# A change to a kernel

A Trainium2 kernel in raw Bass. Each change is traced through the code before it is run; then its result is given, and at the end why.

## The inputs

From the reference program:

~~~python
D_MODEL = 1024
BATCH = 1
SEQ = 512
DEPTH = 2
N_CONV_LAYERS = DEPTH // 2
N_ATTN_LAYERS = DEPTH - N_CONV_LAYERS
CONV_WIDTH = 31
HEAD_DIM = 64
N_Q_HEADS = D_MODEL // HEAD_DIM
N_KV_HEADS = 4
GQA_GROUP = N_Q_HEADS // N_KV_HEADS
WINDOW = 128
ROPE_THETA = 10000.0
N_EXPERTS = 16
N_GROUPS = 4
EXPERTS_PER_GROUP = N_EXPERTS // N_GROUPS
TOP_K = 2
D_EXPERT = D_MODEL // 2
EXPERT_BLOCK = 256
LN_EPS = 1e-5
NEG_INF = -1e30
DEEPNORM_ALPHA = (2.0 * DEPTH) ** 0.25
DEEPNORM_BETA = (8.0 * DEPTH) ** -0.25
kernel_name = "yoco_conformer_swa_sink_grouped_moe"
_drawn_inputs = setup_inputs
def setup_inputs(seed: int = 0) -> dict:
    key = jax.random.key(seed)
    ks = iter(jax.random.split(key, 32))
    f32 = jnp.float32
    def nrm(shape, scale):
        return jax.random.normal(next(ks), shape, f32) * scale
    D, E, F = D_MODEL, N_EXPERTS, D_EXPERT
    nA, nB = N_CONV_LAYERS, N_ATTN_LAYERS
    kvd = N_KV_HEADS * HEAD_DIM
    inp = {}
    inp['x'] = jax.random.normal(next(ks), (BATCH, SEQ, D), f32)
    inp['positions'] = jnp.broadcast_to(jnp.arange(SEQ, dtype=jnp.int32), (BATCH, SEQ))
    inp['conv_w1'] = nrm((nA, D, 2 * D), D ** -0.5)
    inp['conv_b1'] = nrm((nA, 2 * D), 0.02)
    inp['conv_dw'] = nrm((nA, CONV_WIDTH, D), CONV_WIDTH ** -0.5)
    inp['conv_dwb'] = nrm((nA, D), 0.02)
    inp['conv_ln_g'] = 1.0 + nrm((nA, D), 0.02)
    inp['conv_ln_b'] = nrm((nA, D), 0.02)
    inp['conv_w2'] = nrm((nA, D, D), D ** -0.5 * DEEPNORM_BETA)
    inp['conv_b2'] = nrm((nA, D), 0.02)
    inp['kv_w'] = jnp.concatenate([nrm((D, kvd), D ** -0.5),
                                   nrm((D, kvd), D ** -0.5 * DEEPNORM_BETA)], axis=1)
    inp['kv_b'] = nrm((2 * kvd,), 0.02)
    inp['attn_wq'] = nrm((nB, D, N_Q_HEADS * HEAD_DIM), D ** -0.5)
    inp['attn_bq'] = nrm((nB, N_Q_HEADS * HEAD_DIM), 0.02)
    inp['attn_sinks'] = nrm((nB, N_Q_HEADS), 1.0)
    inp['attn_wo'] = nrm((nB, N_Q_HEADS * HEAD_DIM, D), D ** -0.5 * DEEPNORM_BETA)
    inp['attn_bo'] = nrm((nB, D), 0.02)
    inp['router_w'] = nrm((D, E), D ** -0.5)
    inp['router_b'] = nrm((E,), 0.01)
    inp['moe_w_gate'] = nrm((DEPTH, E, D, F), D ** -0.5)
    inp['moe_w_up'] = nrm((DEPTH, E, D, F), D ** -0.5)
    inp['moe_w_down'] = nrm((DEPTH, E, F, D), F ** -0.5 * DEEPNORM_BETA)
    inp['ln_g'] = 1.0 + nrm((DEPTH, 2, D), 0.02)
    inp['ln_b'] = nrm((DEPTH, 2, D), 0.02)
    return inp
def setup_inputs(seed=0):
    import zlib
    import numpy as np
    out = dict(_drawn_inputs(seed))
    spreads = {}
    factors = {'conv_b1': 3.088,
     'conv_ln_g': 2.805,
     'conv_ln_b': 4.327,
     'kv_b': 3.937,
     'attn_bq': 44.364,
     'attn_sinks': 8.0}
    for name, (base, spread) in spreads.items():
        noise = np.random.default_rng([zlib.crc32(name.encode()), seed]).standard_normal(out[name].shape)
        drawn = base * np.exp(spread * noise) if base else spread * noise
        out[name] = __import__('jax').numpy.asarray(drawn.astype(out[name].dtype))
    for name, factor in factors.items():
        out[name] = (out[name] * factor).astype(out[name].dtype)
    return out
~~~

## The kernel

This version passes the check below. Parts that the changes do not touch are left out, as marked.

~~~python
import math
from contextlib import ExitStack
import concourse.bass as bass
from concourse import mybir
F32 = mybir.dt.float32
BF16 = mybir.dt.bfloat16
I32 = mybir.dt.int32
U32 = mybir.dt.uint32
ALU = mybir.AluOpType
ACT = mybir.ActivationFunctionType
AX = mybir.AxisListType
P = 128
D = 1024
S = 512
T = S // P
KD = D // P
CW = 31
HD = 64
HH = HD // 2
NQ = D // HD
NKV = 4
GQ = NQ // NKV
KVD = NKV * HD
E = 16
NG = 4
EPG = E // NG
F = D // 2
DEPTH = 2
CAP = 64
NBLK = S // CAP
QUADS = 4
QROWS = P // QUADS
DVE_TILES = 5
SHIFTS = 4
GRP = P // SHIFTS
ROUNDS = 8
REPW = S + SHIFTS * (ROUNDS - 1)
ALPHA = (2.0 * DEPTH) ** 0.25
EPS = 1e-5
NEG = -1e30
THETA = 10000.0
NLN = 5 * T
PB1, PDWB, PGAM, PBET, NPRM = 0, 16, 24, 32, 40
TWO_PI = 2.0 * math.pi
def two_pi_parts():
    parts, rest = [], TWO_PI
    for bits in (6, 15, 24):
        part = math.floor(rest * 2.0 ** bits) / 2.0 ** bits
        parts.append(part)
        rest -= part
    return parts + [rest]
MAGIC = 1.5 * 2 ** 23
def trunk(nc, x_in, positions, conv_w1, conv_b1, conv_dw, conv_dwb, conv_ln_g, conv_ln_b,
# ... lines 54 to 56 left out
    out_rows = out.rearrange("a (t p) d -> p (a t) d", p=P)
    xs_dram = nc.dram_tensor("xs_dram", [E * S, D], F32).ap()
    xs_tiles = xs_dram.rearrange("(n h c) (q d) -> q c n h d", h=2, c=QROWS, q=QUADS)
    xs_halves = xs_dram.rearrange("(i p n) (h d) -> i p (n h) d", i=2, p=P, h=2)
    with ExitStack() as ctx:
        def sb(name, shape, dt=F32):
            return ctx.enter_context(nc.sbuf_tensor(name, shape, dt))
        def sem(name):
            return ctx.enter_context(nc.semaphore(name))
        wring = sb("wring", [P, 6, KD * F])
        x_sb = sb("x_sb", [P, T, D])
        arena = sb("arena", [P, 14592])
        rows = sb("rows", [P, 2 * D + KVD * 2])
        lnrow = sb("lnrow", [P, 2, 2, D])
        prm = sb("prm", [NPRM, P])
        prmT = sb("prmT", [P, NPRM])
        dwT = sb("dwT", [P, KD, 32])
        rw = sb("rw", [P, KD, E])
        ident = sb("ident", [P, P])
        upper = sb("upper", [P, P], BF16)
        ones = sb("ones", [P, P], BF16)
        mask = sb("mask", [P, 2 * P])
        rbrow = sb("rbrow", [P, E])
        sinkb = sb("sinkb", [P, NQ])
        pos_i = sb("pos_i", [T, P], I32)
        pos_f = sb("pos_f", [T, P])
        posT = sb("posT", [P, T])
        invf = sb("invf", [P, HH])
        cosb = sb("cosb", [P, T, HH])
        sinb = sb("sinb", [P, T, HH])
        ramp4 = sb("ramp4", [P, NG])
        ramp16 = sb("ramp16", [P, E])
        tbase = sb("tbase", [P, E])
        thr = sb("thr", [P, NBLK - 1])
        half = sb("half", [P, 1])
        mv = sb("mv", [P, NLN, 2])
        vareps = sb("vareps", [P, NLN])
        rstd = sb("rstd", [P, NLN])
        bns = sb("bns", [P, 2, 6])
        zero = sb("zero", [P, 512])
        aff = sb("aff", [P, T, E])
        sel, seln, r1 = (sb(name, [P, E]) for name in ("sel", "seln", "r1"))
        r2, r3 = (sb(name, [P, 2, E]) for name in ("r2", "r3"))
        gs = sb("gs", [P, 5, NG])
        gsm = sb("gsm", [P, 2])
        onehot = sb("onehot", [P, 2, T, E])
        gatev = sb("gatev", [P, 2, T])
        gsum = sb("gsum", [P, T])
        gate_w = sb("gate_w", [P, 2, T])
        mask_b = sb("mask_b", [P, T, E], BF16)
        placef = sb("placef", [P, 2])
        place_i = sb("place_i", [P, 2, T], U32)
        cntf = sb("cntf", [P, 2, E])
        extra = sb("extra", [1, DEPTH, E], I32)
        exs = sb("exs", [P, 2, NQ])
        negm = sb("negm", [P, NQ])
        mxs = sb("mxs", [P, NQ])
        den = sb("den", [P, NQ])
        rden = sb("rden", [P, NQ])
        resrow, bqrow = (rows[:, i * D:(i + 1) * D] for i in range(2))
        rope_w = bqrow[:, 0:4 * T * HH].rearrange("p (a n) -> p a n", a=4)
        kvrow = rows[:, 2 * D:2 * D + 2 * KVD]
        def view(at, *shape):
            n = math.prod(shape)
            v = arena[:, at:at + n]
            if len(shape) == 2:
                v = v.rearrange("p (a b) -> p a b", a=shape[0])
            if len(shape) == 3:
                v = v.rearrange("p (a b c) -> p a b c", a=shape[0], b=shape[1])
            return v
        PADW = REPW + SHIFTS
        xT = view(0, KD, S)
        hpad = view(4096, KD, PADW)
        cv = view(4096 + KD * PADW, KD, S)
        hc = [view(0 + i * D, KD, P) for i in range(2)]
        ntok = [view(2048 + i * D, D) for i in range(2)]
        odd = view(13568, S)
        AT = 4096 + KD * PADW + KD * S
        sgm = [view(AT + i * S, S) for i in range(2)]
        xTt = view(13568, KD, P)
        dw_r = view(AT, D)[0:CW, :]
        dw_a = view(14080, SHIFTS, GRP)[0:ROUNDS * SHIFTS * (KD - DVE_TILES)]
        wrep = view(14208, P)[:, 0:ROUNDS * SHIFTS * (KD - DVE_TILES)]
        fold = view(14336, GRP)
        q_sb = view(0, D // 2)
        k_sb = view(512, KVD)
        tk = [view(768 + i * P, P) for i in range(2)]
        qr = view(1024, NQ, HD)
        kr = view(2048, NKV, 2, HD)
        tq = [view(2560 + i * 256, 256) for i in range(2)]
        kT = view(3072, NKV, S)
        v_sb = view(5120, T, KVD)
        qT = [view(6144 + i * D, KD, P) for i in range(2)]
        pr = [view(8192 + i * D, GQ, 2 * P) for i in range(2)]
        PT = view(10240, KD, P)
        oT = [view(11264 + i * D, KD, P) for i in range(2)]
        RING = 8
        EARLY, LATE = 4096, 4096 + KD * PADW
        xg = [view(i * S, 2, D // QUADS) for i in range(3)]
        xgT = [view(3 * S + i * S, KD, CAP) for i in range(3)]
        ysb = [view(6 * S, S), view(7 * S, S), zero[:, :]]
        sg = [view(AT + i * 256, 256) for i in range(3)]
        hh = [view(AT + 768 + i * 256, 256) for i in range(3)]
        hT = [view(AT + 1536, 2, P), view(AT + 1792, 2, P), view(8192, 2, P)]
        slots = [wring[:, i, :] for i in range(6)] + [view(EARLY, KD * F), view(LATE, KD * F)]
        ring_order = [[0, 1, 2, 3, 6, 7, 4, 5], [5, 0, 1, 2, 3, 4, 6, 7]]
        yg_slots = [(6, 7), (5, 0)]
        yg = [[[slots[pair[t // 2]][:, (2 * (t % 2) + j) * D:(2 * (t % 2) + j + 1) * D] for j in range(2)]
               for t in range(T)] for pair in yg_slots]
        cmp7 = view(AT, E, NBLK - 1)
        KEPT = (E - 2, E - 1)
        spare = lnrow[:, 0, :, :]
        diag = spare[:, 0, :].rearrange("p (j t n) -> p j t n", j=2, t=T)
        hits = spare[:, 1, :].rearrange("p (j t n) -> p j t n", j=2, t=T)
        picks = resrow.rearrange("p (t i d n) -> p t i d n", t=T, i=2, d=2)
        picksT = bqrow.rearrange("p (i n) -> p i n", i=2)
        rows_kept = kvrow[:, P:2 * P]
        place_f, hit, gate_far = (kvrow[:, 2 * P + 8 * i:2 * P + 8 * i + 8].rearrange("p (j t) -> p j t", j=2)
                                  for i in range(3))
        ps = ctx.enter_context(nc.psum_tensor("ps", [P, 8, 512], F32))
        s_x = [sem(f"s_x{t}") for t in range(T)]
        s_small = sem("s_small")
        s_rows = sem("s_rows")
        s_rows1 = sem("s_rows1")
        s_rows2 = sem("s_rows2")
        s_pool0 = sem("s_pool0")
        s_pc = sem("s_pc")
        s_dc = sem("s_dc")
        s_xinit = sem("s_xinit")
        s_prT = sem("s_prT")
        s_prC = sem("s_prC")
        s_x0T = sem("s_x0T")
        s_xTd = sem("s_xTd")
        s_w1 = [sem(f"s_w1_{c}") for c in range(KD)]
        s_w2 = [sem(f"s_w2_{i}") for i in range(2)]
        s_g1 = sem("s_g1")
        s_sgm = sem("s_sgm")
        s_glu = sem("s_glu")
        s_tap = sem("s_tap")
        s_dwzero = sem("s_dwzero")
        s_dwload = sem("s_dwload")
        s_wdw = sem("s_wdw")
        s_rep = [sem(f"s_rep{i}") for i in range(KD - DVE_TILES)]
        s_pec = sem("s_pec")
        s_pecv = sem("s_pecv")
        s_b2 = sem("s_b2")
        s_At = sem("s_At")
        s_mv = sem("s_mv")
        s_rs = sem("s_rs")
        s_nt = sem("s_nt")
        s_Bt = sem("s_Bt")
        s_hc = sem("s_hc")
        s_C = sem("s_C")
        s_cadd = sem("s_cadd")
        s_ln = sem("s_ln")
        s_Dt = sem("s_Dt")
        s_xTt = sem("s_xTt")
        s_lg = sem("s_lg")
        s_aff = sem("s_aff")
        s_mask = sem("s_mask")
        s_rank = sem("s_rank")
        s_rankc = sem("s_rankc")
        s_place = sem("s_place")
        s_extra = sem("s_extra")
        s_scat = sem("s_scat")
        s_ring = [sem(f"s_ring{i}") for i in range(RING)]
        s_xg = [sem(f"s_xg{i}") for i in range(2)]
        s_xgT = sem("s_xgT")
        s_gate = sem("s_gate")
        s_gud = sem("s_gud")
        s_sg = sem("s_sg")
        s_up = sem("s_up")
        s_h = sem("s_h")
        s_ht = sem("s_ht")
        s_hTc = sem("s_hTc")
        s_dn = sem("s_dn")
        s_yc = sem("s_yc")
        s_y = [sem(f"s_y{i}") for i in range(2)]
        s_oxg = sem("s_oxg")
        s_oxgT = sem("s_oxgT")
        s_ogate = sem("s_ogate")
        s_osg = sem("s_osg")
        s_oup = sem("s_oup")
        s_oh = sem("s_oh")
        s_oht = sem("s_oht")
        s_ohTc = sem("s_ohTc")
        s_od = sem("s_od")
        s_oyc = sem("s_oyc")
        s_oy = sem("s_oy")
        s_yg = [sem(f"s_yg{t}") for t in range(T)]
        s_xal = sem("s_xal")
        s_y0g = sem("s_y0g")
        s_cmb = sem("s_cmb")
        s_kept = sem("s_kept")
        s_picks = sem("s_picks")
        s_picksT = sem("s_picksT")
        s_picked = sem("s_picked")
        s_diag = sem("s_diag")
        s_sum = sem("s_sum")
        s_rope = sem("s_rope")
        s_sin = sem("s_sin")
        s_ropeT = sem("s_ropeT")
        s_wkv = sem("s_wkv")
        s_wq = [sem(f"s_wq{i}") for i in range(2)]
        s_wo = [sem(f"s_wo{i}") for i in range(2)]
        bank_full = [sem(f"bank_full{i}") for i in range(3)]
        bank_read = [sem(f"bank_read{i}") for i in range(3)]
        s_kr = sem("s_kr")
        s_qr = sem("s_qr")
        s_S = sem("s_S")
        s_ss = sem("s_ss")
        s_negm = sem("s_negm")
# ... lines 269 to 278 left out
        w2_src = conv_w2[0].rearrange("(j p) n -> p j n", p=P)
        kv_src = kv_w.rearrange("(p k) n -> p k n", k=KD)
        wq_src = attn_wq[0].rearrange("(p k) n -> p k n", k=KD)
        wo_src = attn_wo[0].rearrange("(k p) n -> p k n", p=P)
        gate_src = moe_w_gate.rearrange("l e (p k) f -> p (l e) (k f)", k=KD)
        up_src = moe_w_up.rearrange("l e (p k) f -> p (l e) (k f)", k=KD)
        down_src = moe_w_down.rearrange("l e (h p j) n -> p (l e) h (j n)", h=2, p=P)
        def fillers(t):
            plan = [("Xa Xb", "KV R"), ("Q0", "W0"), ("Q1", "KT"), ("QTa W1", "QTb Da Db E")]
            lag = {"X": 1, "K": 1, "Q": 1, "W": -1, "D": -2, "E": -2, "R": -3}
            units = [[[(u, t + lag[u[0]]) for u in part.split()] for part in pair] for pair in plan]
            return [tuple([(u, n) for u, n in part if 0 <= n < T] for part in pair) for pair in units]
        first_units = [(u, 0) for u in "Xa Xb KV Q0 Q1 KT QTa QTb".split()]
        last_units = [("R", T - 3), ("W0", T - 1), ("Da", T - 2), ("Db", T - 2), ("E", T - 2), ("W1", T - 1),
                      ("R", T - 2), ("Da", T - 1), ("Db", T - 1), ("E", T - 1), ("R", T - 1)]
        order = first_units + [u for t in range(T) for pair in fillers(t) for part in pair for u in part] + last_units
        place = {u: (5 + i % 3, i // 3 + 1) for i, u in enumerate(order)}
        def free(pe, u):
            bank, n = place[u]
            if n > 1:
                pe.wait_ge(bank_read[bank - 5], n - 1)
        def full(eng, u):
            bank, n = place[u]
            eng.wait_ge(bank_full[bank - 5], n)
            return bank
        def taken(eng, u):
            bank, n = place[u]
            eng.wait_ge(bank_read[bank - 5], n)
        DWG = SHIFTS * (KD - DVE_TILES)
        wdw = wring[:, 0, 0:ROUNDS * DWG * GRP].rearrange("p (r g n) -> p r g n", r=ROUNDS, g=DWG)
        FIT = KD * F // REPW
        def shifted(c, q):
            slot_of, at = divmod(SHIFTS * (c - DVE_TILES) + q, FIT)
            return wring[:, 1 + slot_of, at * REPW:(at + 1) * REPW]
        def replicate(eng, c, shifts):
            eng.wait_ge(s_glu, c + 1)
            for s in shifts:
                for q in range(SHIFTS):
                    eng.dma_start(shifted(c, q)[s * GRP:(s + 1) * GRP, :],
                                  hpad[q * GRP:(q + 1) * GRP, c, s:s + REPW]).then_inc(s_rep[c - DVE_TILES], 16)
        def slot(i, *dims):
            v = wring[:, i, :]
            if len(dims) == 1:
                return v.rearrange("p (k n) -> p k n", k=dims[0])
            return v.rearrange("p (k h n) -> p k h n", k=dims[0], h=dims[1])
        def in_register(eng, reg, value):
            if isinstance(value, int):
                return value
            eng.reg_mov(reg, value)
            return eng.snap(reg, min_val=0, max_val=1 << 16)
        @block.sync
        def _(sp):
            def conv_in(c, n):
                at = P * (c % 2)
                for h in range(2):
                    sp.dma_start(slot(c // 2, KD, 2)[:, :, h, at:at + P * n],
                                 w1_src[:, :, h, P * c:P * (c + n)]).then_inc(s_w1[c], 16)
            conv_in(0, 1)
            sp.wait_ge(s_x[T - 1], 16)
            conv_in(1, 1)
            for c in range(2, KD, 2):
                conv_in(c, 2)
            for i in range(2):
                sp.dma_start(slot(4 + i, 4), w2_src[:, 4 * i:4 * i + 4, :]).then_inc(s_w2[i], 16)
            def weights(l, m):
                e, kind = divmod(m, 3)
                r = ring_order[l][m % RING]
                if kind == 2:
                    sp.dma_start(slots[r].rearrange("p (h n) -> p h n", h=2), down_src[:, E * l + e, :, :]
                                 ).then_inc(s_ring[r], 16)
                else:
                    sp.dma_start(slots[r], (gate_src, up_src)[kind][:, E * l + e, :]).then_inc(s_ring[r], 16)
            def consumed(l, m):
                e, kind = divmod(m, 3)
                sp.wait_ge(s_dn if kind == 2 else s_gud, E * l + e + 1)
            for c in range(DVE_TILES, KD):
                replicate(sp, c, (0, 1) if c == KD - 1 else (0, 1, 2, 3))
            sp.wait_ge(s_pec, KD - DVE_TILES)
            weights(0, 0)
            sp.wait_ge(s_xinit, 32)
            for m in range(1, 4):
                weights(0, m)
            sp.wait_ge(s_tap, (CW + 1) * DVE_TILES)
            weights(0, 4)
            sp.wait_ge(s_At, T)
            weights(0, 5)
            sp.wait_ge(s_C, T)
            weights(0, 6)
            weights(0, 7)
            for m in range(RING, 3 * E):
                consumed(0, m - RING)
                weights(0, m)
            consumed(0, 3 * E - 8)
            sp.dma_start(slot(0, KD), kv_src).then_inc(s_wkv, 16)
            consumed(0, 3 * E - 7)
            sp.dma_start(slot(1, KD), wq_src[:, :, 0:512]).then_inc(s_wq[0], 16)
            consumed(0, 3 * E - 6)
            sp.dma_start(slot(2, KD), wq_src[:, :, 512:1024]).then_inc(s_wq[1], 16)
            sp.wait_ge(s_yg[T - 1], 32)
            consumed(0, 3 * E - 5)
            sp.dma_start(slot(3, KD), wo_src[:, :, 0:512]).then_inc(s_wo[0], 16)
            consumed(0, 3 * E - 2)
            sp.dma_start(slot(4, KD), wo_src[:, :, 512:1024]).then_inc(s_wo[1], 16)
            consumed(0, 3 * E - 1)
            weights(1, 0)
            full(sp, ("KV", T - 1))
            weights(1, 1)
            full(sp, ("Q0", T - 1))
            weights(1, 2)
            full(sp, ("Q1", T - 1))
            weights(1, 3)
            full(sp, ("W0", T - 1))
            weights(1, 4)
            full(sp, ("W1", T - 1))
            for m in range(5, RING):
                weights(1, m)
            for m in range(RING, 3 * E):
                consumed(1, m - RING)
                weights(1, m)
            sp.wait_ge(s_ln, 4 * T)
            sp.dma_start(out_rows[:, T - 1, 0:D // 2], x_sb[:, T - 1, 0:D // 2]).then_inc(s_out, 16)
        @block.tensor
        def _(pe):
            g = ctx.enter_context(pe.register("pe_extra"))
            pe.reg_mov(g, 1)
            def transposes(bank, src, signal, count=KD, step=KD):
                for j in range(count):
                    last = pe.transpose(ps[:, bank + j // 4, (j % 4) * P:(j % 4) * P + P],
                                        src(j), ident[:, :])
                last.then_inc(signal, 1)
            pe.wait_ge(s_pool0, 1)
            for t in range(T):
                pe.wait_ge(s_x[t], 16)
                if t >= 2:
                    pe.wait_ge(s_xTd, t - 1)
                transposes(2 * (t % 2), lambda j: x_sb[:, t, j::KD], s_x0T)
            pe.wait_ge(s_xTd, T)
            def parameters():
                pe.wait_ge(s_small, 16 * 7)
                pe.transpose(ps[:, 5, 0:NPRM], prm[:, :], ident[0:NPRM, 0:NPRM])
                for c in range(DVE_TILES):
                    pe.transpose(ps[:, 4, 32 * c:32 * c + CW], dw_r[:, c * P:(c + 1) * P], ident[0:CW, 0:CW])
                pe.wait_ge(s_dwload, 16 * ROUNDS)
                rg = ROUNDS * SHIFTS * (KD - DVE_TILES)
                pe.transpose(ps[:, 5, P:P + rg], dw_a.rearrange("p s c -> p (s c)"), ident[0:rg, 0:rg])
                pe.wait_ge(s_rope, 1)
                pe.transpose(ps[:, 5, 64:64 + T], pos_f[:, :], ident[0:T, 0:T]).then_inc(s_prT, 1)
            for c in range(KD):
                pe.wait_ge(s_w1[c if c < 2 else c - c % 2], 32)
                if c == 2:
                    pe.wait_ge(s_prC, 1)
                if c >= 4:
                    pe.wait_ge(s_glu, c - 3)
                w = slot(c // 2, KD, 2)
                for h in range(2):
                    for k in range(KD):
                        last = pe.matmul(ps[:, 2 * (c % 4) + h, :],
                                         w[:, k, h, (c % 2) * P:(c % 2) * P + P], xT[:, k, :],
                                         start=(k == 0), stop=(k == KD - 1))
                last.then_inc(s_g1, 1)
                if c == 0:
                    parameters()
            pe.wait_ge(s_wdw, 1)
            for c in range(DVE_TILES, KD):
                pe.wait_ge(s_glu, c + 1)
                pe.wait_ge(s_rep[c - DVE_TILES], 16 * SHIFTS * SHIFTS)
                for r in range(ROUNDS):
                    for q in range(SHIFTS):
                        last = pe.matmul(ps[q * GRP:(q + 1) * GRP, 2 * (c % 4), :],
                                         wdw[:, r, SHIFTS * (c - DVE_TILES) + q, :],
                                         shifted(c, q)[:, SHIFTS * r:SHIFTS * r + S],
                                         start=(r == 0), stop=(r == ROUNDS - 1))
                last.then_inc(s_pec, 1)
            def stage_a(t):
                if t >= 1:
                    pe.wait_ge(s_nt, t)
                transposes(0, lambda c: cv[:, c, t * P:(t + 1) * P], s_At)
            def stage_b(t):
                pe.wait_ge(s_nt, t + 1)
                if t >= 1:
                    pe.wait_ge(s_hc, t)
                transposes(2, lambda c: ntok[t % 2][:, c * P:(c + 1) * P], s_Bt)
            def stage_c(t):
                pe.wait_ge(s_hc, t + 1)
                if t == 0:
                    pe.wait_ge(s_w2[0], 16)
                    pe.wait_ge(s_w2[1], 16)
                if t >= 1:
                    pe.wait_ge(s_cadd, t)
                for h in range(2):
                    for c in range(KD):
                        if h == 1 and c == KD // 2 and t + 1 < T:
                            stage_b(t + 1)
                        last = pe.matmul(ps[:, 4 + h, :], hc[t % 2][:, c, :],
                                         slot(4 + c // 4, 4)[:, c % 4, h * 512:(h + 1) * 512],
                                         start=(c == 0), stop=(c == KD - 1))
                last.then_inc(s_C, 1)
            def stage_d(t):
                pe.wait_ge(s_ln, t + 1)
                if t >= 1:
                    pe.wait_ge(s_aff, t)
                    pe.wait_ge(s_rankc, min(t, T - 2))
                transposes(6, lambda j: x_sb[:, t, j::KD], s_Dt)
                pe.wait_ge(s_xTt, t + 1)
                for k in range(KD):
                    last = pe.matmul(ps[:, 6, 0:E], xTt[:, k, :], rw[:, k, :], start=(k == 0), stop=(k == KD - 1))
                last.then_inc(s_lg, 1)
            def rank_products(l, t, bank):
                pe.wait_ge(s_mask, T * l + t + 1)
                for u in range(t + 1):
                    last = pe.matmul(ps[:, bank, 0:E], (upper if u == t else ones)[:, :], mask_b[:, u, :],
                                     start=(u == 0), stop=(u == t))
                if t == T - 1:
                    for u in range(T):
                        last = pe.matmul(ps[:, bank, E:2 * E], ones[:, :], mask_b[:, u, :],
                                         start=(u == 0), stop=(u == T - 1))
                return last
            def stage_r(t):
                if t >= 1:
                    pe.wait_ge(s_rankc, t)
                rank_products(0, t, 7).then_inc(s_rank, 1)
# ... lines 500 to 515 left out
            def half_products(bank, act, w, signal, first=None):
                for k in range(KD):
                    for h in range(2):
                        mm = pe.matmul(ps[h * CAP:(h + 1) * CAP, bank, 0:256], act[:, k, :],
                                       w[:, k, h * 256:(h + 1) * 256], start=(k == 0), stop=(k == KD - 1))
                        if first is not None and k == 0 and h == 0:
                            mm.then_inc(first, 1)
                mm.then_inc(signal, 1)
            def down_products(bank, act, w, signal):
                for j in range(4):
                    for h in range(2):
                        mm = pe.matmul(ps[h * CAP:(h + 1) * CAP, bank, :],
                                       act[:, j % 2, (j // 2) * CAP:(j // 2 + 1) * CAP],
                                       w[:, j, h * 512:(h + 1) * 512], start=(j == 0), stop=(j == 3))
                mm.then_inc(signal, 1)
            def turn_picks(i):
                pe.wait_ge(s_picks, 1)
                if i:
                    pe.wait_ge(s_picked, i)
                for t in range(T):
                    last = pe.transpose(ps[:, 0, t * P:(t + 1) * P], picks[:, t, i, :, :].rearrange("p d n -> p (d n)"),
                                        ident[:, :])
                last.then_inc(s_picksT, 1)
            def sums():
                pe.wait_ge(s_diag, 1)
                pe.wait_ge(s_picked, 2)
                pe.wait_ge(s_sg, DEPTH * E)
                done = pe.snap(g, min_val=1, max_val=4096)
                for t in range(T):
# ... lines 545 to 547 left out
                    def far(first):
                        pe.wait_ge(s_yg[t], 32 * DEPTH)
                        for j in range(2):
                            for h in range(2):
                                last = pe.matmul(halves[h], diag[:, j, t, :], yg[1][t][j][:, h * 512:(h + 1) * 512],
                                                 start=first and j == 0, stop=not first and j == 1)
                        return last
                    def kept(first):
                        for i in range(2):
                            pe.wait_ge(s_yc, DEPTH * E - 1 + i)
                            for h in range(2):
                                part = slice(h * CAP, (h + 1) * CAP)
                                last = pe.matmul(halves[h], picksT[part, i, t * P:(t + 1) * P], ysb[i][part, :],
                                                 start=first and i == 0, stop=not first and i == 1)
                        return last
# ... lines 563 to 569 left out
            def experts(l):
                M0 = E * l
                def loaded(e, kind):
                    m = 3 * e + kind
                    r = ring_order[l][m % RING]
                    pe.wait_ge(s_ring[r], 16 * (3 * E // RING * l + m // RING + 1))
                    return slots[r].rearrange("p (k n) -> p k n", k=4 if kind == 2 else KD)
                def stage_g(e, b):
                    w = loaded(e, 0)
                    pe.wait_ge(s_xgT, e + (M0 + 1))
                    if e or l > 0:
                        pe.wait_ge(s_sg, e + M0)
                    half_products(1, xgT[b], w, s_gate, s_gud if e else None)
                def stage_u(e, b):
                    w = loaded(e, 1)
                    if e or l > 0:
                        pe.wait_ge(s_h, e + M0)
                    half_products(2, xgT[b], w, s_up)
                def stage_h(e, b):
                    pe.wait_ge(s_h, e + (M0 + 1))
                    if e or l > 0:
                        pe.wait_ge(s_hTc, e + M0)
                    for c in range(2):
                        tr = pe.transpose(ps[:, 3, c * P:(c + 1) * P], hh[b][:, c::2], ident[:, :])
                        if e == E - 1 and c == 0:
                            tr.then_inc(s_gud, 1)
                    tr.then_inc(s_ht, 1)
                def stage_y(e, b):
                    w = loaded(e, 2)
                    pe.wait_ge(s_hTc, e + (M0 + 1))
                    if e or l > 0:
                        pe.wait_ge(s_yc, e + M0)
                    down_products(4, hT[b], w, s_dn)
# ... lines 603 to 634 left out
            def unit(u):
# ... lines 636 to 640 left out
                if kind in ("Xa", "Xb", "Da", "Db"):
                    j0 = 0 if kind[1] == "a" else 4
                    for j in range(4):
                        last = pe.transpose(ps[:, bank, j * P:(j + 1) * P], x_sb[:, t, j0 + j::KD], ident[:, :])
                elif kind in ("KV", "Q0", "Q1"):
                    taken(pe, ("Xa", t))
                    taken(pe, ("Xb", t))
                    w = {"KV": s_wkv, "Q0": s_wq[0], "Q1": s_wq[1]}[kind]
                    pe.wait_ge(w, 16)
                    at = {"KV": 0, "Q0": 1, "Q1": 2}[kind]
                    for k in range(KD):
                        last = pe.matmul(ps[:, bank, :], xTt[:, k, :], slot(at, KD)[:, k, :],
# ... lines 653 to 658 left out
                elif kind in ("QTa", "QTb"):
                    h = "ab".index(kind[2])
                    pe.wait_ge(s_qr, 2 * t + h + 1)
                    for j in range(4):
                        i = 8 * h + 2 * j
                        last = pe.transpose(ps[:, bank, j * P:(j + 1) * P],
                                            qr[:, i:i + 2, :].rearrange("p a b -> p (a b)"), ident[:, :])
                elif kind in ("W0", "W1"):
                    h = int(kind[1])
                    pe.wait_ge(s_oT, NKV * (t + 1))
# ... lines 669 to 697 left out
            def turn(t, kh):
                n = NKV * t + kh
                pe.wait_ge(s_pn, n + 1)
                if n >= 1:
                    pe.wait_ge(s_PT, n)
                for i in range(GQ):
                    for s in range(0 if t else 1, 2):
                        last = pe.transpose(ps[:, 2 + i // 2, ((2 * i + s) % 4) * P:((2 * i + s) % 4 + 1) * P],
                                            pr[n % 2][:, i, s * P:(s + 1) * P], ident[:, :])
                last.then_inc(s_PTt, 1)
# ... lines 708 to 721 left out
            for t in range(T):
                scores(t, 0)
                for kh, (early, late) in enumerate(fillers(t)):
                    for u in early:
                        unit(u)
# ... lines 727 to 739 left out
        def _(dve):
# ... lines 741 to 744 left out
            def own(ins):
                done[0] += 1
                ins.then_inc(s_dc, 1)
                dve.wait_ge(s_dc, done[0])
# ... lines 749 to 770 left out
            def glu(c):
                dve.wait_ge(s_g1, c + 1)
                dve.wait_ge(s_sgm, c + 1)
                dve.scalar_tensor_tensor(out=hpad[:, c, CW - 1:CW - 1 + S], in0=ps[:, 2 * (c % 4), :],
                                         scalar=prmT[:, PB1 + c:PB1 + c + 1], in1=sgm[c % 2],
                                         op0=ALU.add, op1=ALU.mult).then_inc(s_glu, 1)
# ... lines 777 to 799 left out
            def moments(src, n, signal):
                for h in range(2):
                    ins = dve.bn_stats(bns[:, h, :], src(h))
                own(ins)
                own(dve.bn_aggr(mv[:, n, :], bns[:, :, :]))
                dve.tensor_scalar(vareps[:, n:n + 1], mv[:, n, 1:2], EPS, None, ALU.add).then_inc(signal, 1)
            def norm_conv(t, n):
                dve.wait_ge(s_At, t + 1)
                moments(lambda h: ps[:, h, :], n, s_mv)
                dve.wait_ge(s_rs, n + 1)
                if t >= 2:
                    dve.wait_ge(s_Bt, t - 1)
                dve.tensor_scalar(ntok[t % 2], ps[:, 0:2, :].rearrange("p a b -> p (a b)"), mv[:, n, 0:1],
                                  rstd[:, n:n + 1], ALU.subtract, ALU.mult).then_inc(s_nt, 1)
# ... lines 814 to 823 left out
            def add_product(t, bank, signal, count):
                for h in range(2):
                    half_x = x_sb[:, t, h * 512:(h + 1) * 512]
                    ins = dve.scalar_tensor_tensor(out=half_x, in0=half_x, scalar=ALPHA, in1=ps[:, bank + h, :],
                                                   op0=ALU.mult, op1=ALU.add)
                ins.then_inc(signal, 1)
                dve.wait_ge(signal, count)
            def route(l, t):
# ... lines 832 to 848 left out
                def first_of_max(score, ramp, out, tmp):
                    own(dve.tensor_reduce(gsm[:, 0:1], score, AX.X, ALU.max))
                    own(dve.scalar_tensor_tensor(out=tmp, in0=score, scalar=gsm[:, 0:1], in1=ramp[:, :],
                                                 op0=ALU.is_equal, op1=ALU.mult))
                    own(dve.tensor_reduce(gsm[:, 1:2], tmp, AX.X, ALU.min))
                    own(dve.tensor_scalar(out, ramp[:, :], gsm[:, 1:2], None, ALU.is_equal))
                first_of_max(gs[:, 4, :], ramp4, gs[:, 0, :], gs[:, 1, :])
                dve.tensor_scalar(gs[:, 1, :], gs[:, 0, :], -NEG, NEG, ALU.mult, ALU.add)
                full = [P, NG, EPG]
                sv = seln[:, :].rearrange("p (g e) -> p g e", g=NG)
                own(dve.tensor_tensor(sv, v, gs[:, 0, :].unsqueeze(2).to_broadcast(full), ALU.mult))
                own(dve.tensor_tensor(sv, sv, gs[:, 1, :].unsqueeze(2).to_broadcast(full), ALU.add))
                first_of_max(seln[:, :], ramp16, onehot[:, 0, t, :], r1[:, :])
                own(dve.scalar_tensor_tensor(out=seln[:, :], in0=onehot[:, 0, t, :], scalar=-3e38, in1=seln[:, :],
# ... lines 863 to 916 left out
            def experts(l):
                M0 = E * l
                W0 = 8 * l
                def turned(i):
                    return dve.transpose(xgT[i].rearrange("p k (h c) -> p h k c", h=2),
                                         xg[i].rearrange("p h (c k) -> p h k c", k=KD))
                def copy_t(e, eh, b, later):
                    arrived = in_register(dve, r_dve, 16 * QUADS * (eh + (W0 + 1)))
                    dve.wait_ge(s_xg[b], arrived)
                    if later or l > 0:
                        dve.wait_ge(s_up, e + (M0 - 1))
                    turned(b).then_inc(s_xgT, 1)
                def gated(e, b, later):
                    dve.wait_ge(s_up, e + (M0 + 1))
                    dve.wait_ge(s_sg, e + (M0 + 1))
                    if later or l > 0:
                        dve.wait_ge(s_ht, e + (M0 - 1))
                    dve.tensor_tensor(hh[b], sg[b], ps[:, 2, 0:256], ALU.mult).then_inc(s_h, 1)
                def copy_h(e, b, later):
                    dve.wait_ge(s_ht, e + (M0 + 1))
                    if later or l > 0:
                        dve.wait_ge(s_dn, e + (M0 - 1))
                    dve.tensor_copy(hT[b].rearrange("p a b -> p (a b)"), ps[:, 3, 0:256]).then_inc(s_hTc, 1)
# ... lines 940 to 962 left out
                def step(e, eh, b, last=False):
                    copy_h(e - 1, 1 - b, True)
                    if not last:
                        copy_t(e + 1, eh + b, 1 - b, True)
                    gated(e, b, True)
                    extras(e)
# ... lines 969 to 996 left out
            def combine_last(n):
                for t in range(T):
                    xt = x_sb[:, t, :]
                    dve.wait_ge(s_sum, t + 1)
                    own(dve.scalar_tensor_tensor(out=xt, in0=xt, scalar=ALPHA,
                                                 in1=ps[:, 2 * t:2 * t + 2, :].rearrange("p a b -> p (a b)"),
                                                 op0=ALU.mult, op1=ALU.add))
                    norm_x(t, n + t, 1, 1, pieces=2 if t == T - 1 else 1)
            def combine(l, n):
                dve.wait_ge(s_xal, T * (l + 1))
                for t in range(T):
# ... lines 1008 to 1011 left out
                    dve.wait_ge(s_y0g, T * l + t + 1)
                    dve.tensor_tensor(x_sb[:, t, :], x_sb[:, t, :], y0, ALU.add).then_inc(s_cmb, 1)
                    dve.wait_ge(s_cmb, T * l + t + 1)
                    norm_x(t, n + t, l, 1)
            experts(0)
# ... lines 1017 to 1032 left out
            def norm_tile(t, n):
                taken(dve, ("W0", t))
                taken(dve, ("W1", t))
                norm_x(t, n + t, 1, 0)
            def take(u, n):
# ... lines 1038 to 1041 left out
                if kind[0] in "XD" or kind in ("KT", "QTa", "QTb"):
                    return
                bank = full(dve, u)
                if kind == "KV":
                    if t >= 1:
                        full(dve, ("KT", t - 1))
                    dve.tensor_tensor(v_sb[:, t, :], ps[:, bank, KVD:2 * KVD], kvrow[:, KVD:2 * KVD], ALU.add)
                    dve.tensor_tensor(k_sb, ps[:, bank, 0:KVD], kvrow[:, 0:KVD], ALU.add
# ... lines 1050 to 1053 left out
                    dve.tensor_copy(kr[:, :, 1, :], kr[:, :, 0, :]).then_inc(s_kr, 1)
                elif kind in ("Q0", "Q1"):
                    h = int(kind[1])
                    if t >= 1:
                        full(dve, ("QT" + "ab"[h], t - 1))
                    dve.tensor_tensor(q_sb, ps[:, bank, :], bqrow[:, h * 512:(h + 1) * 512], ALU.add
                                      ).then_inc(bank_read[bank - 5], 1)
                    taken(dve, u)
                    part = qr[:, 8 * h:8 * h + 8, :]
                    rotate(t, q_sb.rearrange("p (h d) -> p h d", h=8), 8,
                           (part[:, :, 0:HH], part[:, :, HH:HD]), tq).then_inc(s_qr, 1)
                elif kind in ("W0", "W1"):
                    h = int(kind[1])
                    dve.wait_ge(s_xb, t + 1)
# ... lines 1068 to 1105 left out
            for t in range(T):
                soft(t, 0)
                for kh, (early, late) in enumerate(fillers(t)):
                    normed_probs(t, kh)
                    if kh == 0 and t >= 2:
# ... lines 1111 to 1124 left out
        def _(act):
# ... lines 1126 to 1148 left out
            def norm_rows(l, w, signal):
                act.dma_start(lnrow[:, w, 0, :], ln_g[l, w].partition_broadcast(P)).then_inc(signal, 16)
                act.dma_start(lnrow[:, w, 1, :], ln_b[l, w].partition_broadcast(P)).then_inc(signal, 16)
            def later_loads():
                act.wait_ge(s_pool0, 2)
                act.wait_ge(s_w1[KD - 2], 32)
                act.dma_start(rw[:, :, :], router_w.rearrange("(p k) e -> p k e", k=KD)).then_inc(s_rows, 16)
                for w in range(2):
                    norm_rows(0, w, s_rows)
                act.dma_start(rbrow[:, :], router_b.partition_broadcast(P)).then_inc(s_rows, 16)
                act.dma_start(sinkb[:, :], attn_sinks[0].partition_broadcast(P)).then_inc(s_rows, 16)
                clear_rows(0)
            def clear_rows(i):
                act.dma_start(xs_halves[i], zero[:, :].unsqueeze(1).to_broadcast([P, E * S // P, 512])).then_inc(s_xinit, 16)
# ... lines 1163 to 1181 left out
            def silu_conv(t):
                act.wait_ge(s_Bt, t + 1)
                if t >= 2:
                    act.wait_ge(s_C, t - 1)
                for c in range(KD):
                    ins = act.activation(hc[t % 2][:, c, :], ps[:, 2 + c // 4, (c % 4) * P:(c % 4 + 1) * P], ACT.Silu,
                                         bias=prmT[:, PBET + c:PBET + c + 1], scale=prmT[:, PGAM + c:PGAM + c + 1])
                ins.then_inc(s_hc, 1)
            def normed(t):
                act.wait_ge(s_Dt, t + 1)
                act.activation(xTt.rearrange("p a b -> p (a b)"), ps[:, 6:8, :].rearrange("p a b -> p (a b)"),
                               ACT.Copy).then_inc(s_xTt, 1)
                act.wait_ge(s_lg, t + 1)
                act.activation(aff[:, t, :], ps[:, 6, 0:E], ACT.Sigmoid).then_inc(s_aff, 1)
# ... lines 1196 to 1214 left out
            def experts(l):
                M0 = E * l
                def silu(e, b, later):
                    act.wait_ge(s_gate, e + (M0 + 1))
                    if later or l > 0:
                        act.wait_ge(s_h, e + (M0 - 1))
                    act.activation(sg[b], ps[:, 1, 0:256], ACT.Silu).then_inc(s_sg, 1)
# ... lines 1222 to 1250 left out
                if l == 0:
                    act.wait_ge(s_scat, 16 * 2 * T)
                    for t in range(T):
                        act.activation(x_sb[:, t, :], x_sb[:, t, :], ACT.Copy, scale=ALPHA).then_inc(s_xal, 1)
# ... lines 1255 to 1270 left out
            def gated_y(l, t):
                y0 = yg[l][t][0]
                act.wait_ge(s_yg[t], 32 * (l + 1))
                act.activation(y0, y0, ACT.Copy, scale=gate_w[:, 0, t:t + 1]).then_inc(s_y0g, 1)
# ... lines 1275 to 1277 left out
            def take(u):
# ... lines 1279 to 1282 left out
                if kind == "E":
                    bank = full(act, u)
                    act.activation(aff[:, t, :], ps[:, bank, 0:E], ACT.Sigmoid).then_inc(bank_read[bank - 5], 1)
                if into is not None:
                    bank = full(act, u)
                    act.activation(into, ps[:, bank, :].rearrange("p (j n) -> p j n", j=4), ACT.Copy
                                   ).then_inc(bank_read[bank - 5], 1)
# ... lines 1290 to 1299 left out
            def keep_pt(t, kh):
                m = NKV * t + kh
                act.wait_ge(s_PTt, m + 1)
                if m >= 1:
                    act.wait_ge(s_O, m)
                s0 = 0 if t else 1
                pt = PT.rearrange("p (i s) n -> p i s n", s=2)[:, :, s0:2, :]
                src = ps[:, 2:4, :].rearrange("p a (i s n) -> p (a i) s n", i=2, s=2)[:, :, s0:2, :]
                act.activation(pt, src, ACT.Copy).then_inc(s_PT, 1)
            def keep_o(t, kh):
                m = NKV * t + kh
                act.wait_ge(s_O, m + 1)
                if t >= 2 and kh == 0:
                    full(act, ("W1", t - 2))
                act.activation(oT[t % 2][:, 2 * kh:2 * kh + 2, :], ps[:, 4, 0:256].rearrange("p (j n) -> p j n", j=2),
                               ACT.Copy).then_inc(s_oT, 1)
            for i, u in enumerate(first_units):
                take(u)
                if i == 1:
                    gated_y(0, T - 1)
            for t in range(T):
                for kh, (early, late) in enumerate(fillers(t)):
                    if kh:
                        exps(t, kh)
# ... lines 1324 to 1344 left out
        def _(pool):
# ... lines 1346 to 1351 left out
            def own(ins):
                done[0] += 1
                ins.then_inc(s_pc, 1)
                pool.wait_ge(s_pc, done[0])
# ... lines 1356 to 1374 left out
            pool.iota(ramp16[:, :], pattern=[[1, E]], base=-E, channel_multiplier=0, **exact)
            pool.iota(tbase[:, :], pattern=[[S, E]], base=0, channel_multiplier=0, **exact)
            own(pool.iota(thr[:, :], pattern=[[CAP, NBLK - 1]], base=CAP, channel_multiplier=0, **exact))
            for i in range(HH):
                ins = pool.memset(invf[:, i:i + 1], float(THETA ** (-2.0 * i / HD)))
            own(ins)
            pool.wait_ge(s_prC, 1)
            pool.wait_ge(s_g1, 2)
            pool.tensor_tensor(wdw.rearrange("p r g n -> p (r g) n"), wrep.unsqueeze(2).to_broadcast([P, ROUNDS * DWG, GRP]),
                               fold.unsqueeze(1).to_broadcast([P, ROUNDS * DWG, GRP]), ALU.mult).then_inc(s_wdw, 1)
            ang, turns, tmp = rope_w[:, 0, :], rope_w[:, 1, :], rope_w[:, 2, :]
            for t in range(T):
                ins = pool.tensor_scalar(rope_w[:, 0, t * HH:(t + 1) * HH], invf[:, :], posT[:, t:t + 1], None, ALU.mult)
            own(ins)
            own(pool.tensor_scalar(turns, ang, 1.0 / TWO_PI, None, ALU.mult))
            own(pool.tensor_scalar(turns, turns, MAGIC, None, ALU.add))
            own(pool.tensor_scalar(turns, turns, -MAGIC, None, ALU.add))
            for part in two_pi_parts():
                own(pool.tensor_scalar(tmp, turns, part, None, ALU.mult))
                own(pool.tensor_tensor(ang, ang, tmp, ALU.subtract))
            own(pool.tensor_scalar(ang, ang, 3.1415925, -3.1415925, ALU.min, ALU.max))
            pool.tensor_scalar(tmp, ang, 0.5, math.pi / 2, ALU.mult, ALU.add).then_inc(s_rope, 1)
            pool.wait_ge(s_sin, 1)
            sv, cv_ = rope_w[:, 1, :], rope_w[:, 3, :]
            sflat, cflat = (b[:, :, :].rearrange("p t d -> p (t d)") for b in (sinb, cosb))
            own(pool.tensor_tensor(sflat, sv, cv_, ALU.mult))
            pool.tensor_scalar(sflat, sflat, 2.0, None, ALU.mult)
            own(pool.tensor_tensor(cflat, sv, sv, ALU.mult))
            pool.tensor_scalar(cflat, cflat, -2.0, 1.0, ALU.mult, ALU.add).then_inc(s_ropeT, 1)
            def inverse_std(n):
                pool.wait_ge(s_mv, n + 1)
                pool.tensor_tensor(rstd[:, n:n + 1], vareps[:, n:n + 1], half[:, :], ALU.pow).then_inc(s_rs, 1)
            def scatter(l, t):
                if l == 0 and t == 0:
                    pool.wait_ge(s_xinit, 32)
                pool.wait_ge(s_place, T * l + t + 1)
                for j in range(2):
                    pool.indirect_dma_start(out=xs_dram[:, :],
                                            out_offset=bass.IndirectOffsetOnAxis(ap=place_i[:, j, t:t + 1], axis=0),
                                            in_=x_sb[:, t, :], in_offset=None).then_inc(s_scat, 16)
            def fetch(where, n, signal):
                for q in range(QUADS):
                    pool.dma_start(where[q * QROWS:(q + 1) * QROWS, :, :], xs_tiles[q, :, bass.ds(n, 1), :, :]
                                   ).then_inc(signal, 16)
            def experts(l):
                M0 = E * l
                def gather(e, b, later):
                    if later or l > 0:
                        pool.wait_ge(s_xgT, e + (M0 - 1))
                    fetch(xg[b], e * NBLK, s_xg[b])
                def extras(e):
                    n = pool.value_load(extra[0:1, l, bass.ds(e, 1)], min_val=0, max_val=NBLK - 1)
                    with pool.If(n > 0):
                        pool.reg_mov(nth, 1)
                        with pool.Fori(0, n):
                            now = pool.snap(g, min_val=1, max_val=4096)
                            pool.wait_ge(s_oxgT, now)
                            fetch(xg[2], pool.snap(nth, min_val=1, max_val=NBLK - 1) + e * NBLK, s_oxg)
                            pool.reg_add(g, g, 1)
                            pool.reg_add(nth, nth, 1)
                pool.wait_ge(s_scat, 16 * 2 * T * (l + 1))
                gather(0, 0, False)
                gather(1, 1, False)
                pool.wait_ge(s_extra, l + 1)
                extras(0)
                for e in range(2, E):
                    gather(e, e % 2, True)
                    extras(e - 1)
                extras(E - 1)
            def combine(l, n):
                stored = in_register(pool, r_pool, pool.snap(g, min_val=1, max_val=4096) * 32)
                for b in range(2):
                    pool.wait_ge(s_y[b], 32 * (8 * (l + 1) - l))
                pool.wait_ge(s_oy, stored)
                for t in range(T):
                    for j in range(2):
                        pool.indirect_dma_start(out=yg[l][t][j], out_offset=None, in_=xs_dram[:, :],
                                                in_offset=bass.IndirectOffsetOnAxis(ap=place_i[:, j, t:t + 1], axis=0)
                                                ).then_inc(s_yg[t], 16)
                    if t >= 2:
                        inverse_std(n + t - 2)
                for t in range(T - 2, T):
                    inverse_std(n + t)
            for n in range(2 * T):
                if n >= 2 * T - 2:
                    scatter(0, n - (2 * T - 2))
                inverse_std(n)
            for t in range(2, T):
                scatter(0, t)
            experts(0)
            combine(0, 2 * T)
            pool.wait_ge(s_rows1, 16 * 5)
            own(pool.tensor_scalar(resrow, resrow, 1.0 / ALPHA, None, ALU.mult))
            def residual(t):
                full(pool, ("Xa", t))
                full(pool, ("Xb", t))
                pool.tensor_tensor(x_sb[:, t, :], x_sb[:, t, :], resrow, ALU.add).then_inc(s_xb, 1)
            residual(0)
            for t in range(T):
                if t + 1 < T:
                    residual(t + 1)
                else:
                    pool.wait_ge(s_kr, T)
                    pool.iota(rows_kept.rearrange("p (i n) -> p i n", i=2), pattern=[[S, 2], [1, CAP]], base=KEPT[0] * S,
                              channel_multiplier=0, **exact).then_inc(s_kept, 1)
                inverse_std(3 * T + t)
                if t >= 2:
                    scatter(1, t - 2)
            for t in range(T - 2, T):
                scatter(1, t)
            experts(1)
            combine(1, 4 * T)
_INS = ['x', 'positions', 'conv_w1', 'conv_b1', 'conv_dw', 'conv_dwb', 'conv_ln_g', 'conv_ln_b',
        'conv_w2', 'conv_b2', 'kv_w', 'kv_b', 'attn_wq', 'attn_bq', 'attn_sinks', 'attn_wo', 'attn_bo',
        'router_w', 'router_b', 'moe_w_gate', 'moe_w_up', 'moe_w_down', 'ln_g', 'ln_b']
_OUTS = [((1, 512, 1024), 'float32')]
def kernel(**inputs):
    import numpy as _np
    import concourse.bacc as _bacc
    from concourse import mybir as _mybir
    from concourse.bass_utils import run_bass_kernel_spmd as _run
    nc = _bacc.Bacc("TRN2", target_bir_lowering=False, num_devices=1)
    arrays, args = {}, []
    for name in _INS:
        a = _np.ascontiguousarray(inputs[name])
        arrays[f"in_{name}_dram"] = a
        args.append(nc.dram_tensor(f"in_{name}_dram", a.shape, _mybir.dt.from_np(a.dtype), kind="ExternalInput").ap())
    for i, (shape, dtype) in enumerate(_OUTS):
        dt = _mybir.dt.from_np(_np.dtype(dtype))
        args.append(nc.dram_tensor(f"out_{i}_dram", shape, dt, kind="ExternalOutput").ap())
    trunk(nc, *args)
    r = _run(nc, [arrays], core_ids=[0])
    got = tuple(r.results[0][f"out_{i}_dram"] for i in range(len(_OUTS)))
    return got[0]
~~~

## The check

Each version is built for the chip and then run in the instruction-level simulator with its race detector on. The run must end, and the outputs must be finite and agree with the reference within bounds. A version can fail by a data race, a semaphore race, a deadlock, NaN or inf, wrong values, a read of memory that it has not written, or a refusal by the build. The simulator fills memory that was never written with NaN and refuses most reads of bytes that still belong to an earlier tile.

## Change 1, to the kernel above

~~~diff
--- before.py
+++ after.py
@@ -159,8 +159,8 @@
         hh = [view(AT + 768 + i * 256, 256) for i in range(3)]
         hT = [view(AT + 1536, 2, P), view(AT + 1792, 2, P), view(8192, 2, P)]
         slots = [wring[:, i, :] for i in range(6)] + [view(EARLY, KD * F), view(LATE, KD * F)]
-        ring_order = [[0, 1, 2, 3, 6, 7, 4, 5], [5, 0, 1, 2, 3, 4, 6, 7]]
-        yg_slots = [(6, 7), (5, 0)]
+        ring_order = [[0, 1, 2, 3, 6, 7, 4, 5], [5, 6, 7, 0, 1, 2, 3, 4]]
+        yg_slots = [(6, 7), (5, 6)]
         yg = [[[slots[pair[t // 2]][:, (2 * (t % 2) + j) * D:(2 * (t % 2) + j + 1) * D] for j in range(2)]
                for t in range(T)] for pair in yg_slots]
         cmp7 = view(AT, E, NBLK - 1)
@@ -381,17 +381,12 @@
             sp.dma_start(slot(4, KD), wo_src[:, :, 512:1024]).then_inc(s_wo[1], 16)
             consumed(0, 3 * E - 1)
             weights(1, 0)
-            full(sp, ("KV", T - 1))
+            sp.wait_ge(s_cmb, T)
             weights(1, 1)
-            full(sp, ("Q0", T - 1))
             weights(1, 2)
-            full(sp, ("Q1", T - 1))
-            weights(1, 3)
-            full(sp, ("W0", T - 1))
-            weights(1, 4)
-            full(sp, ("W1", T - 1))
-            for m in range(5, RING):
-                weights(1, m)
+            for m, u in enumerate(("KV", "Q0", "Q1", "W0", "W1")):
+                full(sp, (u, T - 1))
+                weights(1, 3 + m)
             for m in range(RING, 3 * E):
                 consumed(1, m - RING)
                 weights(1, m)
@@ -1477,8 +1472,10 @@
                     pool.wait_ge(s_kr, T)
                     pool.iota(rows_kept.rearrange("p (i n) -> p i n", i=2), pattern=[[S, 2], [1, CAP]], base=KEPT[0] * S,
                               channel_multiplier=0, **exact).then_inc(s_kept, 1)
+                if t == T - 1:
+                    scatter(1, t - 2)
                 inverse_std(3 * T + t)
-                if t >= 2:
+                if t == T - 2:
                     scatter(1, t - 2)
             for t in range(T - 2, T):
                 scatter(1, t)
~~~

### Trace

1. The diff, hunk by hunk.
   - Hunk 1: `ring_order[1]` becomes `[5, 6, 7, 0, 1, 2, 3, 4]` and `yg_slots[1]` becomes `(5, 6)`. It touches weight slots 0 to 7, where slots 6 and 7 are arena views, plus `s_ring` and the layer-1 `yg` targets.
   - Hunk 2: on the SP queue, layer-1 loads m = 1 and 2 now follow `sp.wait_ge(s_cmb, T)`. Loads m = 3 to 7 follow `full` on KV, Q0, Q1, W0 and W1 of tile 3.
   - Hunk 3: on Pool, `scatter(1, 1)` moves in front of `inverse_std(3 * T + 3)`. `scatter(1, 0)` stays after `inverse_std(3 * T + 2)`.

2. Addresses, in floats per partition of `arena`. `REPW` = 512 + 4·7 = 540 and `PADW` = 544, so `KD * PADW` = 4352.
   - `EARLY` = 4096, so slot 6 is [4096, 8192).
   - `LATE` = 8448, so slot 7 is [8448, 12544).
   - Attention: `kT = view(3072, NKV, S)` is [3072, 5120), `v_sb = view(5120, T, KVD)` is [5120, 6144), and `qT` is [6144, 8192).
   - `pr` is [8192, 10240), `PT` is [10240, 11264), and `oT` is [11264, 13312).
   - Slot 6 therefore covers half of `kT`, all of `v_sb` and all of `qT`. Slot 7 covers most of `pr`, all of `PT`, and `oT` up to 12544.

3. Which loads go where in layer 1, by `r = ring_order[l][m % RING]`?
   - m = 0 goes to slot 5, m = 1 to slot 6, m = 2 to slot 7, m = 3 to slot 0, m = 4 to slot 1, m = 5 to slot 2, m = 6 to slot 3, and m = 7 to slot 4.
   - The old order put m = 6 and 7 in slots 6 and 7, issued after `full(sp, ("W1", T - 1))`, when attention had produced its last product.
   - The new code issues slots 6 and 7 after `s_cmb` reaches 4.

4. Does `s_cmb` >= 4 cover the earlier users of slots 6 and 7?
   - Layer 0's `yg` sits in (6, 7). DVE's `dve.tensor_tensor(x_sb[:, t, :], x_sb[:, t, :], y0, ALU.add).then_inc(s_cmb, 1)` is the printed last step per tile.
   - Layer-0 weights there are covered by the preceding `consumed(0, 3 * E - 1)`, which is `s_dn` >= 16.
   - The previous contents are therefore released, as far as the printed lines show.

5. Does it also cover the next users, the attention buffers?
   - First trip: DVE's `take` of ("KV", 0) runs `dve.tensor_tensor(v_sb[:, t, :], ps[:, bank, KVD:2 * KVD], ...)`, writing [5120, 5376) after `full(dve, u)`.
   - The KV product on PE waits for the Xa and Xb banks to be read and for `pe.wait_ge(w, 16)` with w = `s_wkv`. None of these is `s_ring[6]`.
   - SP issues `weights(1, 1)` as soon as `s_cmb` is 4, and its DMA writes all of [4096, 8192), including those 256 floats.
   - The first printed wait for that DMA is `loaded(0, 1)` in the PE's `experts(1)`. With r = 6 it waits for 16·(6·1 + 0 + 1) = 112 on `s_ring[6]`, after attention.
   - SP waits for no attention event before the issue, and DVE's printed KV path waits for no slot-6 load. The two writes are unordered.

6. Could the copy simply finish first and be harmless?
   - The Trainium skill's DMA page says only the full completion increment tells that data has landed, so finishing early on the clock orders nothing.
   - Middle trip: at t = 1, `v_sb[:, 1, :]` is [5376, 5632), with the same lack of order. Last trip: at t = 3 it is [5888, 6144), again unguarded.
   - The load also comes well before attention can be over, because KV of tile 3 is only waited for before m = 3.
   - If the DMA lands late, it replaces keys and values with up weights. If it lands early, attention has overwritten expert 0's up weights by the time `stage_u(0, ...)` reads them. One side is damaged on every schedule in which the load lands before attention's last use of slot 6.

7. Slot 7, m = 2 (expert 0's down weights).
   - ACT's `act.activation(pt, src, ACT.Copy).then_inc(s_PT, 1)` writes `PT` [10240, 11264) inside [8448, 12544).
   - `keep_o` writes `oT[0]` [11264, 12288).
   - Their waits are `s_PTt`, `s_O` and bank fulls, never `s_ring[7]`. This is the same conflict a second time.

8. The other slots.
   - m = 3 enters slot 0 (kv weights) after KV of tile 3, and m = 4 enters slot 1 (`wq` first half) after Q0.
   - m = 5 enters slot 2 after Q1, m = 6 enters slot 3 (`wo` first half) after W0, and m = 7 enters slot 4 after W1. Each `full` follows the last reader, so these close.
   - Counts: 48 loads over 8 slots give 6 per slot per layer, agreeing with `3 * E // RING * l`.

9. `yg_slots[1] = (5, 6)`.
   - The final uses are m = 40 in slot 5 (expert 13 up) and m = 41 in slot 6 (expert 13 down).
   - Pool's layer-1 `combine` waits for `s_y[b]` >= 32·15 = 480, plus `s_oy`. The store lines are left out, but the positions in the ring (m = 40 and 41) match the old pair (5, 0). No new conflict shows.

10. Can the new `s_cmb` wait deadlock SP?
    - Tile 3's combine needs `gated_y(0, T - 1)`, which ACT runs after taking Xa and Xb of tile 0. Those need only `x_sb` tile 0.
    - The kv, wq and wo loads are already issued. No printed edge leads back to SP.

11. Pool reorder.
    - `scatter(1, 1)` waits for `s_place` >= 4 + 2 = 6, now before `inverse_std(15)`.
    - On PE, `last_units` starts with ("R", 1) before ("W0", 3), so tile 1's ranks need nothing from tile 3's norm. DVE's order of placing against `norm_tile(3)` is in left-out lines, so a hang is not shown and stays open.

12. Weighing. The slot-6 and slot-7 loads against `v_sb`, `qT`, `PT` and `oT` are unordered on every schedule and are met at the start of attention. That comes before any comparison of outputs and before the moved scatter. The forecast is a data race between the DMA of `weights(1, 1)` and attention's writes in the arena. Wrong values would follow behind it.

Verdict before the run: it fails with a data race (chance of passing: 2 in 100).

### Result

The version failed with a data race.

~~~text
RaceCondition: Single-core race (core 0)
WRITE(arena) without proper synchronization with prior op WRITE(arena) that updates s_ring6 to 112, but this WRITE only waited on s_ring6 >= 96. The prior op is SDMA packets on HWDGE queue of SP (qSPDynamicHW) engines 0,1,2,3,4,5,6,7,8,9,10,11,12,13,14,15 (#106 on engine 0).
Prior Instruction I-215 :  SP DMACopy wait:S[s_cmb]>=4 out=[dt.float32@arena_set+4096:[[14592, 128], [1, 4096]]] in=[dt.float32@in_moe_w_up_dram_set+8388608:[[4096, 128], [1, 4096]]] queue=qSPDynamicHW mode=Copy oob_is_err=True cce_op=AluOpType.bypass single_packet=False ant_dge_precooked=True  update:S[s_ring6]+=16
Current Instruction I-7227 : DVE TensorTensor wait:S[bank_full2]>=1 out=[dt.float32@arena_set+5120:[[14592, 128], [1, 256]]] in=[dt.float32@ps_set+3840:[[4096, 128], [1, 256]], dt.float32@rows_set+2304:[[2560, 128], [1, 256]]] op=AluOpType.add 
~~~

## Trying a fix

Step 5 found it: I-215 is `weights(1, 1)`, waiting on `s_cmb` >= 4 and raising `s_ring6` to 112. I-7227 is the DVE add into `v_sb` at arena 5120, covered on `s_ring6` only to 96. Step 7's slot 7 conflict needs the same cure.

~~~diff
--- before.py
+++ after.py
@@ -382,10 +382,8 @@
             consumed(0, 3 * E - 1)
             weights(1, 0)
-            sp.wait_ge(s_cmb, T)
-            weights(1, 1)
-            weights(1, 2)
-            for m, u in enumerate(("KV", "Q0", "Q1", "W0", "W1")):
+            for u, loads in (("KV", (3,)), ("Q0", (4,)), ("Q1", (5,)), ("W0", (1, 6)), ("W1", (2, 7))):
                 full(sp, (u, T - 1))
-                weights(1, 3 + m)
+                for m in loads:
+                    weights(1, m)
             for m in range(RING, 3 * E):
                 consumed(1, m - RING)
~~~

W0 of tile 3 waits for `s_oT` >= 16, hence all sixteen output products, so slot 6 is free. W1 is the last reader of `oT`, which frees slot 7. Each slot still gets one load before m = 8, so the counts hold. The ring order and the moved scatter stay. The main remaining risk is a hang if DVE places tile 1 after `norm_tile(3)`; R of tile 1 precedes W0 in `last_units`, which makes that unlikely. Chance of passing: 84 in 100.

The patched version passed the check.

The run confirms that `weights(1, 1)` behind W0 and `weights(1, 2)` behind W1 of tile 3 order slots 6 and 7 after attention; it was not made on a chip. The patch cures the fault and keeps the ring order, the pair `(5, 6)` and the moved scatter, none of them tested alone. It gives up filling both slots early. That DVE's placing raises no hang was a guess at left-out lines.

## Why change 1 failed

The deciding rule comes from the message: an overwrite must be ordered behind the completion of the earlier write. The Trainium skill's DMA page agrees that landed data is known only from the full increment. Before the change, slots 6 and 7 were filled at m = 6 and 7, after `full(sp, ("W1", T - 1))`.

A chip is harmed too: the load can overwrite live keys or values, or attention overwrites weights that `stage_u` reads later.

The trace in hindsight. The forecast was right, and step 5 decided it. The slot-7 conflict of step 7 was never run as a separate failure; the patched version lacks it, since m = 2 now follows W1.

Step 11 left a hang open over left-out DVE lines; the patched version keeps the moved `scatter(1, 1)` and passes, so that order does not hang in the simulator. Step 9, which also rested on left-out store lines, is borne out as far as the check goes, since the pair `(5, 6)` stays and passes. Step 10, that the `s_cmb` wait does not block SP, is borne out by the message: I-215, which waits on `s_cmb` >= 4, had been issued before I-7227. The patch then removes that wait.

To carry over. When a ring order is permuted so that slots aliasing an arena are filled earlier, compare each slot's float range with the buffers live between the new issue point and the last read of its load, including buffers not yet written at the issue. A wait that releases the previous user does not cover the users that come next.
